# Completion wait for the normalised-row stores carried from the output-projection stage into the routing stage

A Trainium2 kernel in raw Bass, reviewed for correctness before it was run.

## The reference

~~~python
import math
import jax
import jax.numpy as jnp
from jax import lax
import numpy as np
D_MODEL = 1024
BATCH = 1
SEQ = 1024
DEPTH = 1
D_SSM = D_MODEL // 2
SSM_GROUP = 16
N_SSM_GROUPS = D_SSM // SSM_GROUP
SSM_STATE = 64
HEAD_DIM = 64
D_ATTN = D_MODEL - D_SSM
N_HEADS = D_ATTN // HEAD_DIM
N_KV_HEADS = 2
GQA = N_HEADS // N_KV_HEADS
D_KV = N_KV_HEADS * HEAD_DIM
D_IN = D_SSM + D_ATTN + 6 * D_KV + 3 * N_HEADS
CMP_BLOCK = 32
CMP_STRIDE = 16
SEL_BLOCK = 64
SEL_TOPK = 16
N_LOCAL_BLOCKS = 2
WINDOW = 512
Q_BLOCK = 128
N_BUCKETS = 32
MAX_DISTANCE = 128
N_GROUPS = 4
EXPERTS_PER_GROUP = 8
TOPK_EXPERT = 2
D_EXPERT = D_MODEL // 4
EPS = 1e-6
NEG = -1e30
BIG = 1e9
kernel_name = 'hymba_s5_nsa_hier_moe_block'
def _rmsnorm(x, g):
    x32 = x.astype(jnp.float32)
    y = x32 * lax.rsqrt(jnp.mean(x32 * x32, axis=-1, keepdims=True) + EPS)
    return (y * g.astype(jnp.float32)).astype(x.dtype)
def _t5_bucket(dist):
    n = jnp.maximum(dist, 0)
    max_exact = N_BUCKETS // 2
    nf = jnp.maximum(n, 1).astype(jnp.float32)
    large = max_exact + (jnp.log(nf / max_exact) / math.log(MAX_DISTANCE / max_exact)
                         * (N_BUCKETS - max_exact)).astype(jnp.int32)
    large = jnp.minimum(large, N_BUCKETS - 1)
    return jnp.where(n < max_exact, n, large)
def _masked_softmax(s, valid):
    p = jax.nn.softmax(jnp.where(valid, s, NEG), axis=-1)
    return jnp.where(valid, p, 0.0)
def _s5_mixer(u, a_re, a_im, b_re, b_im, c_re, c_im, d, log_dt, w_glu):
    bsz, seq, _ = u.shape
    f32 = jnp.float32
    u32 = u.astype(f32).reshape(bsz, seq, N_SSM_GROUPS, SSM_GROUP)
    lam = lax.complex(a_re.astype(f32), a_im.astype(f32))
    dt = jnp.exp(log_dt.astype(f32))[:, None]
    lam_bar = jnp.exp(lam * dt)
    b = lax.complex(b_re.astype(f32), b_im.astype(f32))
    b_bar = ((lam_bar - 1.0) / lam)[..., None] * b
    c = lax.complex(c_re.astype(f32), c_im.astype(f32))
    bu = jnp.einsum('blgh,gph->blgp', u32, b_bar)
    a = jnp.broadcast_to(lam_bar, bu.shape)
    def combine(left, right):
        a1, b1 = left
        a2, b2 = right
        return a1 * a2, a2 * b1 + b2
    _, states = lax.associative_scan(combine, (a, bu), axis=1)
    y = jnp.real(jnp.einsum('blgp,ghp->blgh', states, c)) + d.astype(f32) * u32
    y = jax.nn.gelu(y.reshape(bsz, seq, D_SSM)).astype(u.dtype)
    ya, yb = jnp.split(y @ w_glu, 2, axis=-1)
    return ya * jax.nn.sigmoid(yb)
def _nsa_mixer(q, k_cmp, v_cmp, k_sel, v_sel, k_win, v_win, gates,
               cmp_pos, cmp_w1, cmp_w2, rel_bias):
    f32 = jnp.float32
    bsz, seq = q.shape[:2]
    dtype = q.dtype
    scale = HEAD_DIM ** -0.5
    q = q.reshape(bsz, seq, N_KV_HEADS, GQA, HEAD_DIM)
    kvs = [a.reshape(bsz, seq, N_KV_HEADS, HEAD_DIM) for a in (k_cmp, v_cmp, k_sel, v_sel, k_win, v_win)]
    k_cmp, v_cmp, k_sel, v_sel, k_win, v_win = kvs
    bias_tab = rel_bias.astype(f32).reshape(N_BUCKETS, N_KV_HEADS, GQA)
    t = jnp.arange(seq)
    n_cmp = (seq - CMP_BLOCK) // CMP_STRIDE + 1
    cidx = np.arange(n_cmp)[:, None] * CMP_STRIDE + np.arange(CMP_BLOCK)[None, :]
    def compress(kv, i):
        blocks = kv[:, cidx] + cmp_pos[i][None, None, :, None, :]
        hid = jax.nn.gelu(jnp.einsum('bnlhd,lde->bnhe', blocks, cmp_w1[i]))
        return jnp.einsum('bnhe,ef->bnhf', hid, cmp_w2[i])
    kc = compress(k_cmp, 0)
    vc = compress(v_cmp, 1)
    cmp_end = jnp.asarray(cidx[:, -1])
    dist_c = t[:, None] - cmp_end[None, :]
    valid_c = dist_c >= 0
    bias_c = bias_tab[_t5_bucket(dist_c)].transpose(2, 3, 0, 1)
    s_c = jnp.einsum('bthgd,bnhd->bhgtn', q, kc).astype(f32) * scale + bias_c
    p_c = _masked_softmax(s_c, valid_c)
    o_cmp = jnp.einsum('bhgtn,bnhd->bthgd', p_c.astype(dtype), vc)
    n_sel = seq // SEL_BLOCK
    cs = np.arange(n_cmp)[:, None] * CMP_STRIDE
    ss = np.arange(n_sel)[None, :] * SEL_BLOCK
    overlap = np.clip(np.minimum(cs + CMP_BLOCK, ss + SEL_BLOCK) - np.maximum(cs, ss), 0, None) / CMP_BLOCK
    overlap = jnp.asarray(overlap, dtype=f32)
    imp = jnp.einsum('bhgtn,nj->bhtj', p_c, overlap)
    j = jnp.arange(n_sel)[None, :]
    blk_t = (t // SEL_BLOCK)[:, None]
    forced = (j == 0) | ((j <= blk_t) & (j > blk_t - N_LOCAL_BLOCKS))
    future = j > blk_t
    imp = jnp.where(forced, BIG, jnp.where(future, -BIG, imp))
    n_top = min(SEL_TOPK, n_sel)
    _, sel_idx = lax.top_k(imp, n_top)
    k_blk = k_sel.reshape(bsz, n_sel, SEL_BLOCK, N_KV_HEADS, HEAD_DIM).transpose(0, 3, 1, 2, 4)
    v_blk = v_sel.reshape(bsz, n_sel, SEL_BLOCK, N_KV_HEADS, HEAD_DIM).transpose(0, 3, 1, 2, 4)
    pad = ((0, 0), (WINDOW, 0), (0, 0), (0, 0))
    k_win_p = jnp.pad(k_win, pad)
    v_win_p = jnp.pad(v_win, pad)
    bi = jnp.arange(bsz)[:, None, None, None]
    hi = jnp.arange(N_KV_HEADS)[None, :, None, None]
    inner = jnp.arange(SEL_BLOCK)
    win_off = jnp.arange(Q_BLOCK + WINDOW) - WINDOW
    n_sk = n_top * SEL_BLOCK
    def query_block(c):
        t0 = c * Q_BLOCK
        tq = t0 + jnp.arange(Q_BLOCK)
        qc = lax.dynamic_slice_in_dim(q, t0, Q_BLOCK, axis=1)
        ic = lax.dynamic_slice_in_dim(sel_idx, t0, Q_BLOCK, axis=2)
        ks = k_blk[bi, hi, ic].reshape(bsz, N_KV_HEADS, Q_BLOCK, n_sk, HEAD_DIM)
        vs = v_blk[bi, hi, ic].reshape(bsz, N_KV_HEADS, Q_BLOCK, n_sk, HEAD_DIM)
        pos_s = (ic[..., None] * SEL_BLOCK + inner).reshape(bsz, N_KV_HEADS, Q_BLOCK, n_sk)
        dist_s = tq[None, None, :, None] - pos_s
        bias_s = jnp.moveaxis(bias_tab[_t5_bucket(dist_s), hi], -1, 2)
        s_s = jnp.einsum('bqhgd,bhqsd->bhgqs', qc, ks).astype(f32) * scale + bias_s
        p_s = _masked_softmax(s_s, (dist_s >= 0)[:, :, None])
        o_s = jnp.einsum('bhgqs,bhqsd->bqhgd', p_s.astype(dtype), vs)
        kw = lax.dynamic_slice_in_dim(k_win_p, t0, Q_BLOCK + WINDOW, axis=1)
        vw = lax.dynamic_slice_in_dim(v_win_p, t0, Q_BLOCK + WINDOW, axis=1)
        pos_w = t0 + win_off
        dist_w = tq[:, None] - pos_w[None, :]
        valid_w = (dist_w >= 0) & (dist_w < WINDOW) & (pos_w[None, :] >= 0)
        bias_w = bias_tab[_t5_bucket(dist_w)].transpose(2, 3, 0, 1)
        s_w = jnp.einsum('bqhgd,bkhd->bhgqk', qc, kw).astype(f32) * scale + bias_w
        p_w = _masked_softmax(s_w, valid_w)
        o_w = jnp.einsum('bhgqk,bkhd->bqhgd', p_w.astype(dtype), vw)
        return o_s, o_w
    o_sel, o_win = lax.map(query_block, jnp.arange(seq // Q_BLOCK))
    def unblock(o):
        return jnp.moveaxis(o, 0, 1).reshape(bsz, seq, N_KV_HEADS, GQA, HEAD_DIM)
    g = jax.nn.sigmoid(gates.astype(f32)).reshape(bsz, seq, N_KV_HEADS, GQA, 3).astype(dtype)
    o = g[..., 0:1] * o_cmp + g[..., 1:2] * unblock(o_sel) + g[..., 2:3] * unblock(o_win)
    return o.reshape(bsz, seq, D_ATTN)
def _hier_moe(h, rg_w, rg_b, re_w, re_b, w_gate, w_up, w_down):
    f32 = jnp.float32
    bsz, seq, d = h.shape
    ht = h.reshape(-1, d)
    pg = jax.nn.softmax((ht @ rg_w + rg_b).astype(f32), axis=-1)
    g_val, g_idx = lax.top_k(pg, 1)
    le = (jnp.einsum('td,ode->toe', ht, re_w) + re_b).astype(f32)
    le = jnp.take_along_axis(le, g_idx[:, :, None], axis=1)[:, 0]
    pe = jax.nn.softmax(le, axis=-1)
    e_val, e_idx = lax.top_k(pe, TOPK_EXPERT)
    e_val = e_val / jnp.sum(e_val, axis=-1, keepdims=True)
    w = g_val * e_val
    coef = jnp.sum(jax.nn.one_hot(e_idx, EXPERTS_PER_GROUP, dtype=f32) * w[..., None], axis=1)
    out = jnp.zeros_like(ht)
    for o in range(N_GROUPS):
        c_o = jnp.where(g_idx == o, coef, 0.0).astype(h.dtype)
        hid = jax.nn.silu(jnp.einsum('td,edf->tef', ht, w_gate[o])) * jnp.einsum('td,edf->tef', ht, w_up[o])
        out = out + jnp.einsum('tef,efd->td', hid * c_o[:, :, None], w_down[o])
    return out.reshape(bsz, seq, d)
def setup_inputs(seed: int = 0) -> dict:
    key = jax.random.key(seed)
    ks = jax.random.split(key, 28)
    def nrm(k, shape, scale):
        return scale * jax.random.normal(k, shape, dtype=jnp.float32)
    L = DEPTH
    G, P, H = N_SSM_GROUPS, SSM_STATE, SSM_GROUP
    return {
        'x': nrm(ks[0], (BATCH, SEQ, D_MODEL), 1.0),
        'norm1_g': 1.0 + nrm(ks[1], (L, D_MODEL), 0.02),
        'norm2_g': 1.0 + nrm(ks[2], (L, D_MODEL), 0.02),
        'final_g': 1.0 + nrm(ks[3], (D_MODEL,), 0.02),
        'w_in': nrm(ks[4], (L, D_MODEL, D_IN), D_MODEL ** -0.5),
        'w_out': nrm(ks[5], (L, D_SSM + D_ATTN, D_MODEL), (D_SSM + D_ATTN) ** -0.5),
        'ssm_a_re': -0.5 + nrm(ks[6], (L, G, P), 0.01),
        'ssm_a_im': math.pi * jnp.arange(P, dtype=jnp.float32)[None, None, :] + nrm(ks[7], (L, G, P), 0.01),
        'ssm_b_re': nrm(ks[8], (L, G, P, H), (0.5 / H) ** 0.5),
        'ssm_b_im': nrm(ks[9], (L, G, P, H), (0.5 / H) ** 0.5),
        'ssm_c_re': nrm(ks[10], (L, G, H, P), (0.5 / P) ** 0.5),
        'ssm_c_im': nrm(ks[11], (L, G, H, P), (0.5 / P) ** 0.5),
        'ssm_d': nrm(ks[12], (L, G, H), 1.0),
        'ssm_log_dt': jax.random.uniform(ks[13], (L, G), dtype=jnp.float32,
                                         minval=math.log(1e-3), maxval=math.log(1e-1)),
        'ssm_w_glu': nrm(ks[14], (L, D_SSM, 2 * D_SSM), D_SSM ** -0.5),
        'cmp_pos': nrm(ks[15], (L, 2, CMP_BLOCK, HEAD_DIM), 0.02),
        'cmp_w1': nrm(ks[16], (L, 2, CMP_BLOCK, HEAD_DIM, HEAD_DIM), (CMP_BLOCK * HEAD_DIM) ** -0.5),
        'cmp_w2': nrm(ks[17], (L, 2, HEAD_DIM, HEAD_DIM), HEAD_DIM ** -0.5),
        'rel_bias': nrm(ks[18], (N_BUCKETS, N_HEADS), 0.5),
        'router_g_w': nrm(ks[19], (L, D_MODEL, N_GROUPS), D_MODEL ** -0.5),
        'router_g_b': nrm(ks[20], (L, N_GROUPS), 0.01),
        'router_e_w': nrm(ks[21], (L, N_GROUPS, D_MODEL, EXPERTS_PER_GROUP), D_MODEL ** -0.5),
        'router_e_b': nrm(ks[22], (L, N_GROUPS, EXPERTS_PER_GROUP), 0.01),
        'exp_w_gate': nrm(ks[23], (L, N_GROUPS, EXPERTS_PER_GROUP, D_MODEL, D_EXPERT), D_MODEL ** -0.5),
        'exp_w_up': nrm(ks[24], (L, N_GROUPS, EXPERTS_PER_GROUP, D_MODEL, D_EXPERT), D_MODEL ** -0.5),
        'exp_w_down': nrm(ks[25], (L, N_GROUPS, EXPERTS_PER_GROUP, D_EXPERT, D_MODEL), D_EXPERT ** -0.5),
    }
def reference(x, norm1_g, norm2_g, final_g, w_in, w_out, ssm_a_re, ssm_a_im, ssm_b_re, ssm_b_im,
              ssm_c_re, ssm_c_im, ssm_d, ssm_log_dt, ssm_w_glu, cmp_pos, cmp_w1, cmp_w2, rel_bias,
              router_g_w, router_g_b, router_e_w, router_e_b, exp_w_gate, exp_w_up, exp_w_down):
    o_q = D_SSM
    o_kv = D_SSM + D_ATTN
    o_g = o_kv + 6 * D_KV
    for l in range(DEPTH):
        h = _rmsnorm(x, norm1_g[l])
        z = h @ w_in[l]
        u_ssm = z[..., :o_q]
        q = z[..., o_q:o_kv]
        k_cmp, v_cmp, k_sel, v_sel, k_win, v_win = jnp.split(z[..., o_kv:o_g], 6, axis=-1)
        gates = z[..., o_g:]
        y_ssm = _s5_mixer(u_ssm, ssm_a_re[l], ssm_a_im[l], ssm_b_re[l], ssm_b_im[l],
                          ssm_c_re[l], ssm_c_im[l], ssm_d[l], ssm_log_dt[l], ssm_w_glu[l])
        y_attn = _nsa_mixer(q, k_cmp, v_cmp, k_sel, v_sel, k_win, v_win, gates,
                            cmp_pos[l], cmp_w1[l], cmp_w2[l], rel_bias)
        x = x + jnp.concatenate([y_ssm, y_attn], axis=-1) @ w_out[l]
        h = _rmsnorm(x, norm2_g[l])
        x = x + _hier_moe(h, router_g_w[l], router_g_b[l], router_e_w[l], router_e_b[l],
                          exp_w_gate[l], exp_w_up[l], exp_w_down[l])
    return _rmsnorm(x, final_g)
_drawn_inputs = setup_inputs
def setup_inputs(seed=0):
    import zlib
    import numpy as np
    out = dict(_drawn_inputs(seed))
    spreads = {}
    factors = {'norm1_g': 2.764,
     'final_g': 9.041,
     'ssm_a_re': 64.0,
     'cmp_pos': 10.549,
     'router_g_b': 20.438,
     'router_e_b': 14.583,
     'norm2_g': 3.429,
     'ssm_a_im': 3.291,
     'ssm_b_re': 4.794,
     'ssm_b_im': 4.429,
     'ssm_c_re': 4.357,
     'ssm_c_im': 4.263,
     'ssm_log_dt': 3.47}
    for name, (base, spread) in spreads.items():
        noise = np.random.default_rng([zlib.crc32(name.encode()), seed]).standard_normal(out[name].shape)
        drawn = base * np.exp(spread * noise) if base else spread * noise
        out[name] = jnp.asarray(drawn.astype(out[name].dtype))
    for name, factor in factors.items():
        out[name] = (out[name] * factor).astype(out[name].dtype)
    return out
~~~

## The kernel before

This version passed the check below.

Parts that the change does not touch are left out, as marked.

~~~python
from contextlib import ExitStack
import numpy as np
import concourse.bass as bass
from concourse import mybir
F32 = mybir.dt.float32
BF16 = mybir.dt.bfloat16
I32 = mybir.dt.int32
U32 = mybir.dt.uint32
ALU = mybir.AluOpType
ACT = mybir.ActivationFunctionType
AX = mybir.AxisListType
P = 128
T = 1024
D = 1024
NT = T // P
KD = D // P
EPS = 1e-6
MASKED = -1e30
GROUPS, GH, STATE, STEPS = 32, 16, 64, 8
GL = GROUPS // 2
CHUNKS = T // STEPS
HEADS, KV, HD = 8, 2, 64
GQA = HEADS // KV
CMP_BLOCK, CMP_STRIDE, WINDOW = 32, 16, 512
NCMP = (T - CMP_BLOCK) // CMP_STRIDE + 1
BUCKETS, MAX_DIST = 32, 128
NEAR = 2 * P
O_KV, O_GATE, D_IN = 1024, 1792, 1816
NG, EPG, E, DE = 4, 8, 32, 256
SLOT_TILES_EXTRA = 15
DUMMY = 2 * T
NEAR_W = NEAR + P
NC = NCMP + 1
CMP_TM = NC + 8 * (NT - 1)
CMP_Y = CMP_TM + 7
# ... lines 36 to 92 left out
def stage_project(nc, d, m, psum, sem, sb):
# ... lines 94 to 114 left out
    root_done = sem("root_done")
    ss_done, inverse_done, xn_ready = sem("ss_done"), sem("inverse_done"), [sem("xn_even_ready"), sem("xn_odd_ready")]
    t_done, t_out = sem("t_done"), sem("t_out")
    w_loaded, w_used = [sem("w_even"), sem("w_odd")], sem("w_used")
# ... lines 119 to 141 left out
    with nc.Block() as block:
# ... lines 143 to 182 left out
        def _(act):
            act.wait_ge(consts_in, 32)
            for q in range(NT // 2 + 1):
# ... lines 186 to 192 left out
                if q:
                    i = 2 * q - 1
                    act.wait_ge(inverse_done, q)
                    nc.scalar.mul(xbuf[:, i % 4], xbuf[:, i % 4], rstd[:, i:i + 1]).then_inc(xn_ready[1], 1)
            for k, (kind, load, n, half, dst) in enumerate(jobs):
                bank = psum[4 + k % 4]
# ... lines 199 to 225 left out
        def _(pe):
            pe.wait_ge(consts_in, 32)
            for i in range(NT):
                pe.wait_ge(xn_ready[i % 2], i // 2 + 1)
                for half in range(2):
                    n = 2 * i + half
# ... lines 232 to 263 left out
        def _(dve):
            chain = Chain(dve, chain_s)
            V = nc.vector
            def normalise(q):
# ... lines 268 to 270 left out
                dve.sem_inc(inverse_done, 1)
                V.tensor_scalar(xbuf[:, i % 4], xbuf[:, i % 4], rstd[:, i:i + 1], None, ALU.mult).then_inc(xn_ready[0], 1)
            dve.wait_ge(consts_in, 32)
            normalise(0)
# ... lines 275 to 284 left out
def inverse_root(nc, chain, out, root, ss, t):
    V = nc.vector
# ... lines 287 to 294 left out
def s5_parameters(nc, dve, chain, m, s5, bri, cri, tmp, psum, s5_in, raw_t, exp_in, exp_out):
    V = nc.vector
# ... lines 297 to 419 left out
def stage_s5(nc, d, m, psum, sem, sb):
    V = nc.vector
# ... lines 422 to 645 left out
def stage_compress(nc, d, m, psum, sem, sb):
    V = nc.vector
    near_cols, cmp_cols = NEAR_W, CMP_STRIDE * CMP_Y
    rows_d = nc.dram_tensor("bias_rows", (HEADS, near_cols + cmp_cols), F32, kind="Internal").ap()
# ... lines 650 to 850 left out
def stage_attend(nc, d, m, psum, sem, sb):
    V = nc.vector
# ... lines 853 to 942 left out
                ins.then_inc(qk_done, 1)
            def transposes(k):
                pe.wait_ge(e_done, exps[k + 1])
                for r in range(first_round[k], first_round[k + 1]):
                    if r >= 2:
                        pe.wait_ge(t_out[r % 2], (r - 2) // 2 + 1)
                    item, n0, w = rounds[r]
                    if item is None:
                        pe.wait_ge(o_ready, n0 + 1)
                    for n in range(w):
                        src = m["oacc"][:, n0, n * P:n * P + P] if item is None else prob[:, k % 2, (n0 + n) * P:(n0 + n + 1) * P]
                        ins = nc.tensor.transpose(psum[4 + r % 2][:, n * P:n * P + P], src, m["ident"])
                    ins.then_inc(t_done, 1)
            def outputs(k):
                c, h, brs = items[k]
                for r in of_item[k][-2:]:
                    pe.wait_ge(t_out[r % 2], r // 2 + 1)
                if h == 0 and c >= 1:
                    pe.wait_ge(o_out, 2 * c)
                at = 0
                for br in brs:
                    vals = m["vs"] if br == 0 else m["vw"]
                    b = blocks(c, br)
                    for n, kb in enumerate(b):
                        ins = nc.tensor.matmul(psum[6 + br][:, h * HD:h * HD + HD], pt[:, k % 2, at * P:at * P + P],
                                               vals[:, kb, (h // GQA) * HD:(h // GQA) * HD + HD], start=n == 0, stop=n == len(b) - 1)
                        at += 1
                ins.then_inc(pv_done, 1)
            scores(0)
            for k in range(len(items)):
                if k + 1 < len(items):
                    scores(k + 1)
                transposes(k)
                if k >= 1:
                    outputs(k - 1)
            outputs(len(items) - 1)
            r = len(rounds) - 1
            pe.wait_ge(o_ready, NT)
            pe.wait_ge(t_out[r % 2], (r - 2) // 2 + 1)
            for n in range(4):
                ins = nc.tensor.transpose(psum[4 + r % 2][:, n * P:n * P + P], m["oacc"][:, NT - 1, n * P:n * P + P], m["ident"])
            ins.then_inc(t_done, 1)
        @block.vector
        def _(dve):
            chain = Chain(dve, chain_s)
            def biased(k):
                c, h, brs = items[k]
                n = len(blocks(c, brs[0])) * P
                s = scores_at[k % 2].rearrange("p (j n) -> p j n", j=len(brs))[:, :, 0:n]
                w = min(NEAR, n)
                dve.wait_ge(qk_done, k + 1)
                chain.note(V.tensor_tensor(s[:, :, n - w:n], s[:, :, n - w:n], bc(m["near"][:, h, NEAR - w:NEAR], len(brs), 1), ALU.add))
                if brs == (1,) and c >= WINDOW // P:
                    chain.note(V.tensor_tensor(s[:, 0, 0:P], s[:, 0, 0:P], m["far"], ALU.add))
                chain.sync()
                if k >= 2:
                    dve.wait_ge(e_done, exps[k - 1])
                V.tensor_reduce(nmax[:, k % 2, 0:len(brs)], s, axis=AX.X, op=ALU.max, negate=True).then_inc(max_done, 1)
            biased(0)
            for k in range(len(items)):
                if k + 1 < len(items):
                    biased(k + 1)
                for r in range(first_round[k], first_round[k + 1]):
                    if r % 2 == 1:
                        evict(dve, V.tensor_copy, r)
                if k and last_of_tile[k - 1]:
                    mix(nc, dve, chain, m, psum, items[k - 1][0], k, pv_done, sums, coef, tmp, o_out, o_ready)
            mix(nc, dve, chain, m, psum, NT - 1, len(items), pv_done, sums, coef, tmp, o_out, o_ready)
            if (len(rounds) - 1) % 2:
                evict(dve, V.tensor_copy, len(rounds) - 1)
def psum_pair(psum, n):
    a = psum[n]
    return bass.AP(tensor=a.tensor, offset=a.offset, ap=[list(a.ap[0]), [1, 1024]])
def mix(nc, dve, chain, m, psum, c, products, pv_done, sums, coef, tmp, o_out, o_ready):
    V = nc.vector
    heads = "p (h e) -> p h e"
    dve.wait_ge(pv_done, products)
    chain(V.reciprocal(coef[:], sums[:, :, c]))
    gates = m["gates"][:, c].rearrange("p (h b) -> p b h", b=3)
    chain(V.tensor_tensor(coef[:], coef[:], gates[:, 1:3], ALU.mult))
    if c >= 1:
        dve.wait_ge(o_ready, c)
    for br in range(2):
        V.tensor_tensor(tmp[:, br].rearrange(heads, h=HEADS), psum[6 + br].rearrange(heads, h=HEADS),
                        bc(coef[:, br], HD, 2), ALU.mult).then_inc(o_out, 1)
def stage_out(nc, d, m, psum, sem, sb):
    V = nc.vector
    xn = sb("xn2", [P, 2, D])
    h2t = sb("h2t", [P, 2, KD, P])
    junk = sb("junk", [P, D])
    ss = sb("ss2", [P, NT])
    root = sb("root2", [P, NT])
    rstd = sb("rstd2", [P, NT])
    newton = sb("newton2", [P, 2])
    o_done, x_done, ss_done, root_done = sem("o_done"), sem("x1_done"), sem("ss2_done"), sem("root2_done")
    xn_ready, stored = sem("xn2_ready"), [sem("xn_even_stored"), sem("xn_odd_stored")]
    t_done, t_out, l_done, l_out = sem("t2_done"), sem("t2_out"), sem("l_done"), sem("l_out")
    chain_s = sem("out_chain")
    xn_rows = m["xn_rows"].rearrange("(i p) n -> i p n", p=P)
    with nc.Block() as block:
        @block.sync
        def _(sp):
            for i in range(NT):
                sp.wait_ge(xn_ready, i + 1)
                sp.dma_start(xn_rows[i], xn[:, i % 2]).then_inc(stored[i % 2], 16)
                if i < UN:
                    load_down(nc, d, m, sp, i, i)
                elif i < UN + 2:
                    load_gate_up(nc, d, m, sp, i - 2, i - 2)
            sp.wait_ge(o_done, 2 * NT)
            for b in range(2):
                load_gate_up(nc, d, m, sp, b, b)
            for k in range(2):
                sp.wait_ge(stored[k], 16 * NT // 2)
        @block.scalar
        def _(act):
            for i in range(NT):
                act.wait_ge(x_done, 2 * i + 2)
                nc.scalar.activation(junk[:], m["x1"][:, i], ACT.Square, accum_out=ss[:, i:i + 1]).then_inc(ss_done, 1)
                act.wait_ge(ss_done, i + 1)
                nc.scalar.activation(root[:, i:i + 1], ss[:, i:i + 1], ACT.Sqrt, bias=m["eps"], scale=1.0 / D
                                     ).then_inc(root_done, 1)
        @block.tensor
        def _(pe):
            def project(i, half):
                n = 2 * i + half
                if n >= 4:
                    pe.wait_ge(x_done, n - 3)
                for k in range(KD):
                    src = m["ys"][:, k] if k < 4 else m["at"][:, k - 4]
                    ins = nc.tensor.matmul(psum[n % 4], src[:, i * P:i * P + P],
                                           m["wout"][:, k, half * 512:half * 512 + 512], start=k == 0, stop=k == KD - 1)
                ins.then_inc(o_done, 1)
            def transposes(i):
                pe.wait_ge(x_done, 2 * i + 2)
                for half in range(2):
                    n = 2 * i + half
                    if n >= 2:
                        pe.wait_ge(t_out, n - 1)
                    for k in range(4):
                        src = m["x1"][:, i, :].rearrange("p (q k) -> p k q", k=KD)[:, 4 * half + k]
                        ins = nc.tensor.transpose(psum[4 + half][:, k * P:k * P + P], src, m["ident"])
                    ins.then_inc(t_done, 1)
            def route(i):
                pe.wait_ge(t_out, 2 * i + 2)
                if i >= 2:
                    pe.wait_ge(l_out, i - 1)
                for k in range(KD):
                    ins = nc.tensor.matmul(psum[6 + i % 2][:, 0:NG + E], h2t[:, i % 2, k], m["rw"][:, k],
                                           start=k == 0, stop=k == KD - 1)
                ins.then_inc(l_done, 1)
            pe.wait_ge(m["wout_in"], 16)
            pe.wait_ge(m["r_in"], 16 * 8)
            project(0, 0)
            project(0, 1)
            for i in range(NT):
                if i + 1 < NT:
                    project(i + 1, 0)
                transposes(i)
                if i + 1 < NT:
                    project(i + 1, 1)
                route(i)
        @block.vector
        def _(dve):
            chain = Chain(dve, chain_s)
            dve.wait_ge(m["x_in"], 16)
            dve.wait_ge(m["r_in"], 16 * 8)
            def residual(i, half):
                n = 2 * i + half
                dve.wait_ge(o_done, n + 1)
                dst = m["x1"][:, i, half * 512:half * 512 + 512]
                V.tensor_tensor(dst, dst, psum[n % 4], ALU.add).then_inc(x_done, 1)
            def normalise(i):
                inverse_root(nc, chain, rstd[:, i:i + 1], root[:, i:i + 1], ss[:, i:i + 1], newton)
                if i >= 2:
                    dve.wait_ge(stored[i % 2], 16 * (i // 2))
                V.tensor_scalar(xn[:, i % 2], m["x1"][:, i], rstd[:, i:i + 1], None, ALU.mult).then_inc(xn_ready, 1)
            def logits(i):
                dve.wait_ge(l_done, i + 1)
                V.scalar_tensor_tensor(m["logits"][:, i], psum[6 + i % 2][:, 0:NG + E], rstd[:, i:i + 1], m["rb"][:],
                                       ALU.mult, ALU.add).then_inc(l_out, 1)
            def transposed(i):
                if i >= 2:
                    dve.wait_ge(l_done, i - 1)
                for half in range(2):
                    dve.wait_ge(t_done, 2 * i + half + 1)
                    V.tensor_tensor(h2t[:, i % 2, 4 * half:4 * half + 4], psum[4 + half].rearrange("p (k q) -> p k q", k=4),
                                    bc(m["g2"][:, 4 * half:4 * half + 4], P, 2), ALU.mult).then_inc(t_out, 1)
            residual(0, 0)
            residual(0, 1)
            for i in range(NT):
                if i + 1 < NT:
                    dve.wait_ge(root_done, i + 1)
                    normalise(i)
                    residual(i + 1, 0)
                    transposed(i)
                    residual(i + 1, 1)
                else:
                    transposed(i)
                    dve.wait_ge(root_done, i + 1)
                    normalise(i)
                logits(i)
            dve.wait_ge(l_out, NT)
def stage_route(nc, d, m, psum, sem, sb):
    V = nc.vector
    tiles = E + SLOT_TILES_EXTRA
    s1 = {n: sb("r_" + n, [P, NT]) for n in "gmax gsum l1 l2 x inv ms".split()}
    gsel = sb("gsel", [P, NT, NG])
    gt = sb("gt", [P, NT, NG])
    le = sb("le", [P, NT, EPG])
    lt = sb("lt", [P, NT, EPG])
    lw = sb("lw", [P, NT, NG, EPG])
    oh = sb("oh", [P, 2, NT, EPG])
    pick = sb("pick", [P, 2, NT, E])
    sel = sb("sel", [P, NT, E])
    cum = sb("cum", [P, NT + 1, E])
    cnt = sb("cnt", [P, E])
    pos = sb("pos", [P, NT, E])
    over = sb("over_t", [P, E, 7])
    nov = sb("nov", [P, E])
    ovend = sb("ovend", [P, E])
    ovbase = sb("ovbase", [P, E])
    prod = sb("prod", [P, NT, E])
    ch = {n: sb("c_" + n, [P, 2, NT]) for n in "pos eid base m t val".split()}
    cm = sb("cm", [P, 2 * NT, 7])
    ovt = sb("ovt", [P, 16, E])
    ovid = sb("ovid", [P, 16])
    row_hot = sb("row_hot", [P, 2 * NT, P])
    tile_hot = sb("tile_hot", [P, 2 * NT, tiles])
    list_f = sb("list_f", [P, tiles])
    chain_s, exp_in, exp_out = sem("route_chain"), sem("r_exp_in"), sem("r_exp_out")
    zeroed, fg_in = sem("xg_zeroed"), sem("fg_in")
    cum_ready, pos_done, hot_ready, list_done = sem("cum_ready"), sem("pos_done"), sem("hot_ready"), sem("list_done")
    with nc.Block() as block:
        @block.gpsimd
        def _(gp):
            nc.gpsimd.memset(m["xg"][:], 0.0).then_inc(zeroed, 1)
            gp.wait_ge(zeroed, 1)
        @block.sync
        def _(sp):
            sp.dma_start(m["fg"][:], bc(d["final_g"], P, 0)).then_inc(fg_in, 16)
            sp.wait_ge(fg_in, 16)
        @block.scalar
        def _(act):
            act.wait_ge(exp_in, 1)
            nc.scalar.activation(gt[:], gt[:], ACT.Exp).then_inc(exp_out, 1)
            nc.scalar.activation(s1["x"][:], s1["x"][:], ACT.Exp).then_inc(exp_out, 1)
        @block.tensor
        def _(pe):
            pe.wait_ge(cum_ready, 1)
            flat = "p i e -> p (i e)"
            nc.tensor.matmul(psum[0][:, 0:NT * E], m["before"], sel[:].rearrange(flat), start=True, stop=False)
            nc.tensor.matmul(psum[0][:, 0:NT * E], m["ones"], cum[:, 0:NT].rearrange(flat), start=False, stop=True)
            nc.tensor.matmul(psum[1][:, 0:E], m["ones"], cum[:, NT], start=True, stop=True).then_inc(pos_done, 1)
            for n in range(2 * NT):
                if n % NT == 0:
                    pe.wait_ge(hot_ready, n // NT + 1)
                ins = nc.tensor.matmul(psum[2][:, 0:tiles], row_hot[:, n], tile_hot[:, n],
                                       start=n == 0, stop=n == 2 * NT - 1)
            ins.then_inc(list_done, 1)
        @block.vector
        def _(dve):
            chain = Chain(dve, chain_s)
            def tt(o, a, b, op):
                chain(V.tensor_tensor(o, a, b, op))
            def ts(o, a, s, op, s2=None, op2=None):
                chain(V.tensor_scalar(o, a, s, s2, op) if op2 is None else V.tensor_scalar(o, a, s, s2, op, op2))
            def reduce(o, a, op):
                chain(V.tensor_reduce(o, a, axis=AX.X, op=op))
            def top(o, l, t, n, best):
                reduce(best, l, ALU.max)
                tt(t, l, bc(best, n, 2), ALU.is_equal)
                tt(t, t, bc(m["first8"][:, 0:n], NT, 1), ALU.mult)
                reduce(s1["ms"][:], t, ALU.max)
                tt(o, t, bc(s1["ms"][:], n, 2), ALU.is_equal)
            lg = m["logits"][:, :, 0:NG]
            lx = m["logits"][:, :, NG:].rearrange("p i (g e) -> p i g e", g=NG)
            top(gsel[:], lg, gt[:], NG, s1["gmax"][:])
            tt(lw[:], lx, bc(gsel[:], EPG, 3), ALU.mult)
            reduce(le[:], lw[:].rearrange("p i g e -> p i e g"), ALU.add)
            top(oh[:, 0], le[:], lt[:], EPG, s1["l1"][:])
            ts(lt[:], oh[:, 0], MASKED, ALU.mult)
            tt(le[:], le[:], lt[:], ALU.add)
            top(oh[:, 1], le[:], lt[:], EPG, s1["l2"][:])
            tt(gt[:], lg, bc(s1["gmax"][:], NG, 2), ALU.subtract)
            tt(s1["x"][:], s1["l2"][:], s1["l1"][:], ALU.subtract)
            dve.sem_inc(exp_in, 1)
            for k in range(2):
                tt(pick[:, k].rearrange("p i (g e) -> p i g e", g=NG), bc(gsel[:], EPG, 3), bc(oh[:, k], NG, 2), ALU.mult)
            tt(sel[:], pick[:, 0], pick[:, 1], ALU.add)
            chain(V.memset(cum[:, 0], 0.0))
            for i in range(NT):
                tt(cum[:, i + 1], cum[:, i], sel[:, i], ALU.add)
            dve.sem_inc(cum_ready, 1)
            dve.wait_ge(exp_out, 2)
            reduce(s1["gsum"][:], gt[:], ALU.add)
            ts(s1["inv"][:], s1["x"][:], 1.0, ALU.add)
            tt(s1["inv"][:], s1["inv"][:], s1["gsum"][:], ALU.mult)
            chain(V.reciprocal(m["coef"][:, :, 0], s1["inv"][:]))
            tt(m["coef"][:, :, 1], m["coef"][:, :, 0], s1["x"][:], ALU.mult)
            dve.wait_ge(pos_done, 1)
            chain(V.tensor_copy(pos[:].rearrange("p i e -> p (i e)"), psum[0][:, 0:NT * E]))
            chain(V.tensor_copy(cnt[:], psum[1][:, 0:E]))
            tt(over[:], bc(cnt[:], 7, 2), bc(m["over"][:, 0:7], E, 1), ALU.is_gt)
            reduce(nov[:], over[:], ALU.add)
            chain(V.tensor_tensor_scan(ovend[:], m["ones"][:, 0:E], nov[:], 0.0, ALU.mult, ALU.add))
            tt(ovbase[:], ovend[:], nov[:], ALU.subtract)
            ts(ovbase[:], ovbase[:], float(E - 1), ALU.add)
            for name, src in (("pos", None), ("eid", m["row"][:, 0:E]), ("base", ovbase[:])):
                for k in range(2):
                    tt(prod[:], pick[:, k], pos[:] if src is None else bc(src, NT, 1), ALU.mult)
                    reduce(ch[name][:, k], prod[:], ALU.add)
            flat = "p k i -> p (k i)"
            c = {n: t[:].rearrange(flat) for n, t in ch.items()}
            tt(cm[:], bc(c["pos"], 7, 2), bc(m["over"][:, 0:7], 2 * NT, 1), ALU.is_ge)
            reduce(c["m"], cm[:], ALU.add)
            ts(c["t"], c["m"], float(-P), ALU.mult)
            tt(c["pos"], c["pos"], c["t"], ALU.add)
            tt(c["base"], c["base"], c["m"], ALU.add)
            tt(c["base"], c["base"], c["eid"], ALU.subtract)
            ts(c["t"], c["m"], 0.5, ALU.is_gt)
            tt(c["base"], c["base"], c["t"], ALU.mult)
            tt(c["eid"], c["eid"], c["base"], ALU.add)
            chain.note(V.tensor_scalar(ch["val"][:, 0], m["pair"], -float(DUMMY), None, ALU.add))
            ts(ch["val"][:, 1], m["pair"], 1.0 - DUMMY, ALU.add)
            tt(tile_hot[:], bc(c["eid"], tiles, 2), bc(m["row"][:, 0:tiles], 2 * NT, 1), ALU.is_equal)
            tt(tile_hot[:], tile_hot[:], bc(c["val"], tiles, 2), ALU.mult)
            for k in range(2):
                tt(row_hot[:, k * NT:k * NT + NT], bc(ch["pos"][:, k], P, 2), bc(m["row"], NT, 1), ALU.is_equal)
                dve.sem_inc(hot_ready, 1)
            tt(ovt[:], bc(ovend[:], 16, 1), bc(m["row"][:, 0:16], E, 2), ALU.is_le)
            reduce(ovid[:], ovt[:], ALU.add)
            ts(ovid[:], ovid[:], float(E - 1), ALU.min)
            chain(V.tensor_copy(ovid[:, 15:16], ovend[:, E - 1:E]))
            chain(V.tensor_copy(m["ovid"], ovid[:]))
            dve.wait_ge(list_done, 1)
            ts(list_f[:], psum[2][:, 0:tiles], float(DUMMY), ALU.add)
            chain(V.tensor_copy(m["dst"], list_f[:]))
            ts(m["tok"], m["dst"], 1, ALU.arith_shift_right)
UN = 4
# ... lines 1283 to 1289 left out
def stage_experts(nc, d, m, psum, sem, sb):
    V = nc.vector
# ... lines 1292 to 1302 left out
    x_in = [sem(f"e_x{n}") for n in range(UN)]
    stored = [sem(f"e_st{n}") for n in range(2)]
    limits = []
    def gather(gp, n, b, col):
# ... lines 1307 to 1311 left out
    def scatter(gp, n, p, col):
# ... lines 1313 to 1317 left out
        nc.gpsimd.indirect_dma_start(m["y_rows"], bass.IndirectOffsetOnAxis(dst[:, p:p + 1], 0), y[:, p], None,
                                     bounds_check=limits[1], oob_is_err=False).then_inc(stored[p], 16)
    def pe_x(pe, n, b, wait):
        for half in range(2):
# ... lines 1322 to 1354 left out
    def act_y(act, n, p, wait):
        act.wait_ge(s["y_done"], n + 1)
        if wait is not None:
            act.wait_ge(stored[p], wait)
        nc.scalar.copy(y[:, p, 0:512], psum[6]).then_inc(s["y_act"], 1)
    def dve_x(dve, n, p):
# ... lines 1361 to 1367 left out
    def dve_y(dve, n, p, wait):
        dve.wait_ge(s["y_done"], n + 1)
        if wait is not None:
            dve.wait_ge(stored[p], wait)
        V.tensor_copy(y[:, p, 512:], psum[7]).then_inc(s["y_dve"], 1)
    groups = E // UN
# ... lines 1374 to 1393 left out
    with nc.Block() as block:
# ... lines 1395 to 1411 left out
        def _(gp):
# ... lines 1413 to 1429 left out
            def over(k):
                for p in range(2):
                    gp.wait_ge(stored[p], 16 * E // 2)
                gather(gp, k + E, 0, k + E)
                scatter(gp, k + E, 0, k + E)
                gp.wait_ge(stored[0], 16 * k + 8 * E + 16)
            tiles_over(gp, over)
            for p in range(2):
                gp.wait_ge(stored[p], 16 * E // 2)
        @block.tensor
        def _(pe):
# ... lines 1441 to 1498 left out
def stage_final(nc, d, m, psum, sem, sb, out):
    V = nc.vector
# ... lines 1501 to 1504 left out
    root = sb("root3", [P, NT])
    rstd = sb("rstd3", [P, NT])
    newton = sb("newton3", [P, 2])
    y_in = [sem(f"y_in{n}") for n in range(3)]
    x_done, ss_done, root_done, o_done, stored = sem("x2_done"), sem("ss3_done"), sem("root3_done"), sem("o_done3"), [sem("out_even"), sem("out_odd")]
    inverse_done, scaled, last_done = sem("inverse_done3"), sem("scaled"), sem("last_done")
    chain_s = sem("final_chain")
    rows = m["y_rows"].rearrange("(i p k) n -> i p k n", p=P, k=2)
    out_rows = out[0].rearrange("(i p) n -> i p n", p=P)
    def scale(i):
        nc.scalar.wait_ge(inverse_done, i + 1)
        nc.scalar.mul(m["x1"][:, i], m["x1"][:, i], rstd[:, i:i + 1]).then_inc(scaled, 1)
    def store(i):
        if i == NT - 1:
            nc.scalar.wait_ge(last_done, 1)
        else:
            nc.scalar.wait_ge(o_done, i + 1)
        nc.scalar.dma_start(out_rows[i], o[:, i % 2]).then_inc(stored[i % 2], 16)
    with nc.Block() as block:
        @block.sync
        def _(sp):
            for i in range(NT):
                if i >= 3:
                    sp.wait_ge(x_done, i - 2)
                sp.dma_start(yt[:, i % 3], rows[i]).then_inc(y_in[i % 3], 16)
        @block.scalar
        def _(act):
            for i in range(NT):
                act.wait_ge(x_done, i + 1)
                nc.scalar.activation(junk[:], m["x1"][:, i], ACT.Square, accum_out=ss[:, i:i + 1]).then_inc(ss_done, 1)
                act.wait_ge(ss_done, i + 1)
                nc.scalar.activation(root[:, i:i + 1], ss[:, i:i + 1], ACT.Sqrt, bias=m["eps"], scale=1.0 / D
                                     ).then_inc(root_done, 1)
                if i >= 1:
                    scale(i - 1)
                if i >= 2:
                    store(i - 2)
            store(NT - 2)
            store(NT - 1)
            for k in range(2):
                act.wait_ge(stored[k], 16 * NT // 2)
        @block.gpsimd
        def _(gp):
            for i in range(NT - 1):
                gp.wait_ge(scaled, i + 1)
                if i >= 2:
                    gp.wait_ge(stored[i % 2], 16 * (i // 2))
                nc.gpsimd.tensor_tensor(o[:, i % 2], m["x1"][:, i], m["fg"][:], ALU.mult).then_inc(o_done, 1)
        @block.vector
        def _(dve):
            chain = Chain(dve, chain_s)
            def add(i):
                x, c = m["x1"][:, i], m["coef"][:, i]
                dve.wait_ge(y_in[i % 3], 16 * (i // 3 + 1))
                chain(V.scalar_tensor_tensor(x, yt[:, i % 3, 0], c[:, 0:1], x, ALU.mult, ALU.add))
                V.scalar_tensor_tensor(x, yt[:, i % 3, 1], c[:, 1:2], x, ALU.mult, ALU.add).then_inc(x_done, 1)
            add(0)
            for i in range(NT):
                if i + 1 < NT:
                    add(i + 1)
                dve.wait_ge(root_done, i + 1)
                inverse_root(nc, chain, rstd[:, i:i + 1], root[:, i:i + 1], ss[:, i:i + 1], newton)
                dve.sem_inc(inverse_done, 1)
            i = NT - 1
            dve.wait_ge(stored[i % 2], 16 * (i // 2))
            V.scalar_tensor_tensor(o[:, i % 2], m["x1"][:, i], rstd[:, i:i + 1], m["fg"][:], ALU.mult, ALU.mult
                                   ).then_inc(last_done, 1)
def build(nc, d, out, tap=None, upto=99):
    with ExitStack() as ctx:
        banks = ctx.enter_context(nc.psum_tensor("banks", [P, 8 * 512], F32))
        psum = [banks[:, i * 512:(i + 1) * 512] for i in range(8)]
        def sem(name):
            return ctx.enter_context(nc.semaphore(name))
        def allocator(stack):
            return lambda name, shape, dt=F32: stack.enter_context(nc.sbuf_tensor(name, shape, dt))
        def stage(fn, *args):
            with ExitStack() as own:
                fn(nc, d, m, psum, sem, allocator(own), *args)
                if tap:
                    tap(nc, m, fn.__name__)
        keep = allocator(ctx)
        consts, at, _ = constants()
        m = {"consts": keep("consts", [P, consts.shape[1]])}
        for name, (c0, w) in at.items():
            m[name] = m["consts"][:, c0:c0 + w]
        m["x1"] = keep("x1", [P, NT, D])
        m["g2"] = keep("g2", [P, KD])[:]
        m["logits"] = keep("logits", [P, NT, NG + E])
        m["coef"] = keep("coef", [P, NT, 2])
        m["ovid"] = keep("ovid_i", [P, 16], I32)[:]
        m["dst"] = keep("dst", [P, E + SLOT_TILES_EXTRA], I32)[:]
        m["tok"] = keep("tok", [P, E + SLOT_TILES_EXTRA], I32)[:]
        m["xn_rows"] = nc.dram_tensor("xn_rows", (T, D), F32, kind="Internal").ap()
        m["y_rows"] = nc.dram_tensor("y_rows", (2 * T, D), F32, kind="Internal").ap()
        m["wout_in"], m["x_in"], m["r_in"] = sem("wout_in"), sem("x_back_in"), sem("router_in")
        m["w_in"], m["wd_in"] = [sem(f"e_w{n}") for n in range(UN)], [sem(f"e_wd{n}") for n in range(UN)]
        with ExitStack() as most:
            shared = allocator(most)("shared", [P, 24 * 1024])
            used = 0
            def part(pattern, width, **sizes):
                nonlocal used
                used += width
                return shared[:, used - width:used].rearrange(pattern, **sizes)
            m["ys"] = part("p (b t) -> p b t", 4 * T, b=4)
            m["qt"] = part("p (b t) -> p b t", 4 * T, b=4)
            m["at"] = m["qt"]
            for name in ("kct", "vct"):
                m[name] = part("p t -> p t", T)
            for name in ("ksz", "kwz"):
                m[name] = part("p (v t) -> p v t", KV * T, v=KV)
            for name in ("vs", "vw"):
                m[name] = part("p (i n) -> p i n", NT * P, i=NT)
            before = used
            m["u"] = part("p (g n) -> p g n", GROUPS * STEPS * GH, g=GROUPS)
            m["m1t"] = part("p (r g n) -> p r g n", 2 * GL * STEPS * GH, r=2, g=GL)
            used = before
            m["near"] = part("p (h k) -> p h k", HEADS * NEAR, h=HEADS)
            m["oacc"] = part("p (i n) -> p i n", NT * 512, i=NT)
            m["wgu"] = shared[:, 0:before].rearrange("p (b k n) -> p b k n", b=UN, k=KD)
            m["wd"] = shared[:, before:].rearrange("p (b k n) -> p b k n", b=UN, k=2)
            with ExitStack() as attn:
                m["gates"] = allocator(attn)("gates", [P, NT, 3 * HEADS])
                with ExitStack() as ssm:
                    keep = allocator(ssm)
                    m["turn"] = keep("turn", [P, 2, GL, CHUNKS])
                    m["rho"] = keep("rho", [P, GL])
                    m["bbar"] = keep("bbar", [P, 2, GL, GH])
                    m["m2"] = keep("m2", [P, 2, GL, (STEPS + 1) * GH])
                    stage(stage_project)
                    if upto > 1:
                        stage(stage_s5)
                keep = allocator(attn)
                m["wout"] = keep("wout", [P, KD, D])
                if upto > 2:
                    stage(stage_compress)
                m["rw"] = keep("rw", [P, KD, NG + E])
                m["rb"] = keep("rb", [P, NG + E])
                if upto > 3:
                    stage(stage_attend)
                if upto > 4:
                    stage(stage_out)
            m["xg"] = allocator(most)("xg", [P, UN, D])
            m["fg"] = allocator(most)("fg", [P, D])
            if upto > 5:
                stage(stage_route)
            if upto > 6:
                stage(stage_experts)
            if upto > 7:
                stage(stage_final, out)
INPUTS = ['x', 'norm1_g', 'norm2_g', 'final_g', 'w_in', 'w_out', 'ssm_a_re', 'ssm_a_im', 'ssm_b_re', 'ssm_b_im',
          'ssm_c_re', 'ssm_c_im', 'ssm_d', 'ssm_log_dt', 'ssm_w_glu', 'cmp_pos', 'cmp_w1', 'cmp_w2', 'rel_bias',
          'router_g_w', 'router_g_b', 'router_e_w', 'router_e_b', 'exp_w_gate', 'exp_w_up', 'exp_w_down']
def kernel(**inputs):
    import concourse.bacc as bacc
    from concourse.bass_utils import run_bass_kernel_spmd
    nc = bacc.Bacc("TRN2", target_bir_lowering=False, num_devices=1)
    consts, _, tables = constants()
    given = {name: np.ascontiguousarray(inputs[name]) for name in INPUTS}
    given |= {"consts": consts, "tables": tables}
    arrays = {f"in_{name}": a for name, a in given.items()}
    d = {name: nc.dram_tensor(f"in_{name}", a.shape, F32, kind="ExternalInput").ap() for name, a in given.items()}
    out = nc.dram_tensor("out_0", (1, T, D), F32, kind="ExternalOutput").ap()
    build(nc, d, out)
    result = run_bass_kernel_spmd(nc, [arrays], core_ids=[0])
    return result.results[0]["out_0"]
~~~

## The change

The output stage stores eight tiles of normalised rows to `xn_rows` in DRAM, and only the expert gathers read them. Instead of holding the end of `stage_out` until the last stores complete, the kernel makes the two store semaphores long-lived as `m["xn_stored"]` and lets the sync engine wait for them inside `stage_route`. The fixed completion time of the last two stores then overlaps the routing arithmetic. The gathers in `stage_experts` still start only after the rows have landed.

~~~diff
--- before.py
+++ after.py
@@ -1034,9 +1034,9 @@
     root = sb("root2", [P, NT])
     rstd = sb("rstd2", [P, NT])
     newton = sb("newton2", [P, 2])
     o_done, x_done, ss_done, root_done = sem("o_done"), sem("x1_done"), sem("ss2_done"), sem("root2_done")
-    xn_ready, stored = sem("xn2_ready"), [sem("xn_even_stored"), sem("xn_odd_stored")]
+    xn_ready, stored = sem("xn2_ready"), m["xn_stored"]
     t_done, t_out, l_done, l_out = sem("t2_done"), sem("t2_out"), sem("l_done"), sem("l_out")
     chain_s = sem("out_chain")
     xn_rows = m["xn_rows"].rearrange("(i p) n -> i p n", p=P)
     with nc.Block() as block:
@@ -1051,10 +1051,8 @@
                     load_gate_up(nc, d, m, sp, i - 2, i - 2)
             sp.wait_ge(o_done, 2 * NT)
             for b in range(2):
                 load_gate_up(nc, d, m, sp, b, b)
-            for k in range(2):
-                sp.wait_ge(stored[k], 16 * NT // 2)
         @block.scalar
         def _(act):
             for i in range(NT):
                 act.wait_ge(x_done, 2 * i + 2)
@@ -1181,8 +1179,10 @@
         @block.sync
         def _(sp):
             sp.dma_start(m["fg"][:], bc(d["final_g"], P, 0)).then_inc(fg_in, 16)
             sp.wait_ge(fg_in, 16)
+            for k in range(2):
+                sp.wait_ge(m["xn_stored"][k], 16 * NT // 2)
         @block.scalar
         def _(act):
             act.wait_ge(exp_in, 1)
             nc.scalar.activation(gt[:], gt[:], ACT.Exp).then_inc(exp_out, 1)
@@ -1596,8 +1596,9 @@
         m["tok"] = keep("tok", [P, E + SLOT_TILES_EXTRA], I32)[:]
         m["xn_rows"] = nc.dram_tensor("xn_rows", (T, D), F32, kind="Internal").ap()
         m["y_rows"] = nc.dram_tensor("y_rows", (2 * T, D), F32, kind="Internal").ap()
         m["wout_in"], m["x_in"], m["r_in"] = sem("wout_in"), sem("x_back_in"), sem("router_in")
+        m["xn_stored"] = [sem("xn_even_stored"), sem("xn_odd_stored")]
         m["w_in"], m["wd_in"] = [sem(f"e_w{n}") for n in range(UN)], [sem(f"e_wd{n}") for n in range(UN)]
         with ExitStack() as most:
             shared = allocator(most)("shared", [P, 24 * 1024])
             used = 0
~~~

## The check

The check is the build for the chip, then a run in the instruction-level simulator with its race detector on. The run must end, and the outputs must be finite and agree with the reference within bounds. The ways it can end:

A. it passes
B. a data race: two accesses to the same memory (SBUF, PSUM or DRAM) that nothing orders, a PSUM bank conflict among them
C. a semaphore race: a wait that different increments can meet, or an increment or clear that is not ordered with a wait and can change what the wait sees
D. deadlock or hang: instructions wait on each other for ever, whether the build finds the cycle, the simulator stops, or the run times out
E. NaN or inf turns up in an output or on the way
F. wrong values: finite, but they differ from the reference by more than the check allows
G. a read of memory that was never written or still holds another tile's data, or an access out of bounds
H. the build refuses the kernel: no space, an operand or instruction that the hardware rules do not allow, or a check of the builder such as low-precision accumulation
I. the chip stops the program with an error

## The review, before the run

**Semaphores.** `stored` has the same two names, and both versions allocate it from `ctx`, so the change only moves the allocation. Each parity gets four stores of 16, which is 64 = `16 * NT // 2`. Each has one producer queue and rising thresholds. In `stage_out`, DVE waits for `16 * (i // 2)` from i = 2, so its last thresholds are 48 on each parity. The new SP waits ask for 64. No wait is unreachable and nothing clears the semaphore. Safe.

**DRAM `xn_rows`.** The only readers are the gathers in `stage_experts`. SP waits for 64 on both parities before the routing block ends, so the ordering into the next block is the same as before, one block later. Safe.

**Weights and PSUM.** The last two `load_gate_up` calls still follow `sp.wait_ge(o_done, 2 * NT)`. Their own semaphores cover completion. No bank assignment changes. Safe.

**SBUF source of the stores.** The removed lines also held `xn` alive until its last readers had finished. `xn2` is allocated from the `own` stack in `stage`, so its bytes return when `stage_out` returns. At that point the DVE waits prove stores 0 to 5 complete. Stores 6 (`xn[:, 0]`) and 7 (`xn[:, 1]`) may still be reading. Store 7 is issued near the very end, because for i = 7 `normalise(i)` comes after `transposed(i)`.

The question is what reuses those bytes. Count bytes per partition from the end of `shared`, with stack allocation and little padding.

In the attention scope:
- `gates` takes 768, reaching 768.
- `wout` takes 32768, reaching 33536.
- `rw` takes 1152 and `rb` takes 144, reaching 34832.
- `xn2` takes 8192 and spans 34832 to 43024. Slot 1 begins at 38928.

After `attn` closes:
- `xg` takes 16384 and `fg` takes 4096, reaching 20480. Both fall on old `gates` and `wout` bytes, clear of `xn2`.
- `s1` through `lt` reach about 21472, `lw` 22496, `oh` 23008, `pick` 25056, `sel` 26080 and `cum` 27232.
- `cnt`, `pos`, `over`, `nov`, `ovend` and `ovbase` reach 29664, and `prod` reaches 30688.
- `ch` reaches 31072, `cm` 31520, `ovt` 33568 and `ovid` 33632.
- `row_hot` takes 8192 and spans 33632 to 41824.
- `tile_hot` takes 16 × 47 × 4 = 3008 and spans 41824 to 44832.

So `tile_hot` covers the tail of `xn[:, 1]`, and `row_hot` covers nearly all the rest of both slots. Padding to 32 or 64 bytes moves these by a few hundred bytes and does not separate them.

DVE writes `tile_hot` first, in `tt(tile_hot[:], bc(c["eid"], tiles, 2), ..., ALU.is_equal)`, and `row_hot` afterwards. Before that, DVE in `stage_route` waits on `exp_out` (from ACT), `pos_done` (from PE) and its own chain. ACT waits only on `exp_in` and PE on `cum_ready`, both of which come from DVE. None of these passes through SP.

The new `sp.wait_ge(m["xn_stored"][k], 16 * NT // 2)` binds SP alone, in parallel with DVE inside the same block. The boundary between blocks orders the issue of these SP stores, not their completion. The Trainium skill's page "DMA: Bandwidth & Descriptors" says only the full semaphore increment shows that a transfer is done. The kernel itself supports this reading, since stages end with explicit waits such as `sp.wait_ge(fg_in, 16)`.

The result is a write against an unfinished DMA read with no ordering between them. By time the stores probably finish first, because dozens of chained DVE operations precede `tile_hot`. Values would then be right, but a detector that follows ordering should still report the pair.

**Shapes, dtypes, numerics.** Unchanged.

**Least trust:** the DVE writes of `tile_hot` and `row_hot` over the freed `xn2`, against stores 7 and 6. A DVE wait on both semaphores at 64 before the first of these writes would close it, as would keeping `xn2` allocated through routing.

Chances: A 10, B 84, C 2, D 1, E 0, F 1, G 1, H 1, I 0.

Forecast: B.

## The result

The version failed with a data race.

~~~text
RaceCondition: Single-core race (core 0)
WRITE(tile_hot) without proper synchronization with prior op READ(xn2) that updates xn_odd_stored to 64, but this WRITE only waited on xn_odd_stored >= 48. The prior op is SDMA packets on HWDGE queue of SP (qSPDynamicHW) engines 0,1,2,3,4,5,6,7,8,9,10,11,12,13,14,15 (#75 on engine 0).
Prior Instruction I-5740 :  SP DMACopy wait:S[xn2_ready]>=8 out=[dt.float32@xn_rows_set+917504:[[1024, 128], [1, 1024]]] in=[dt.float32@xn2_set+1024:[[2048, 128], [1, 1024]]] queue=qSPDynamicHW mode=Copy oob_is_err=True cce_op=AluOpType.bypass single_packet=False ant_dge_precooked=True  update:S[xn_odd_stored]+=16
Current Instruction I-6485 : DVE TensorTensor wait:S[route_chain]>=68 out=[dt.float32@tile_hot_set:[[752, 128], [1, 752]]] in=[dt.float32@c_eid_set:[[16, 128], [1, 16], [0, 47]], dt.float32@consts_set+640:[[794, 128], [0, 16], [1, 47]]] op=AluOpType.is_equal  update:S[route_chain]++1
~~~

## The repair

A later version passed the same check. Against the failing version:

~~~diff
--- before.py
+++ after.py
@@ -1154,19 +1154,19 @@
     pick = sb("pick", [P, 2, NT, E])
     sel = sb("sel", [P, NT, E])
     cum = sb("cum", [P, NT + 1, E])
     cnt = sb("cnt", [P, E])
     pos = sb("pos", [P, NT, E])
     over = sb("over_t", [P, E, 7])
     nov = sb("nov", [P, E])
     ovend = sb("ovend", [P, E])
     ovbase = sb("ovbase", [P, E])
-    prod = sb("prod", [P, NT, E])
+    prod = sb("prod", [P, 2, NT, E])
     ch = {n: sb("c_" + n, [P, 2, NT]) for n in "pos eid base m t val".split()}
     cm = sb("cm", [P, 2 * NT, 7])
     ovt = sb("ovt", [P, 16, E])
     ovid = sb("ovid", [P, 16])
     row_hot = sb("row_hot", [P, 2 * NT, P])
     tile_hot = sb("tile_hot", [P, 2 * NT, tiles])
     list_f = sb("list_f", [P, tiles])
     chain_s, exp_in, exp_out = sem("route_chain"), sem("r_exp_in"), sem("r_exp_out")
     zeroed, fg_in = sem("xg_zeroed"), sem("fg_in")
@@ -1189,20 +1189,20 @@
             nc.scalar.activation(s1["x"][:], s1["x"][:], ACT.Exp).then_inc(exp_out, 1)
         @block.tensor
         def _(pe):
             pe.wait_ge(cum_ready, 1)
             flat = "p i e -> p (i e)"
             nc.tensor.matmul(psum[0][:, 0:NT * E], m["before"], sel[:].rearrange(flat), start=True, stop=False)
             nc.tensor.matmul(psum[0][:, 0:NT * E], m["ones"], cum[:, 0:NT].rearrange(flat), start=False, stop=True)
             nc.tensor.matmul(psum[1][:, 0:E], m["ones"], cum[:, NT], start=True, stop=True).then_inc(pos_done, 1)
             for n in range(2 * NT):
-                if n % NT == 0:
-                    pe.wait_ge(hot_ready, n // NT + 1)
+                if n % 4 == 0:
+                    pe.wait_ge(hot_ready, n // 4 + 1)
                 ins = nc.tensor.matmul(psum[2][:, 0:tiles], row_hot[:, n], tile_hot[:, n],
                                        start=n == 0, stop=n == 2 * NT - 1)
             ins.then_inc(list_done, 1)
         @block.vector
         def _(dve):
             chain = Chain(dve, chain_s)
             def tt(o, a, b, op):
                 chain(V.tensor_tensor(o, a, b, op))
             def ts(o, a, s, op, s2=None, op2=None):
@@ -1243,39 +1243,40 @@
             dve.wait_ge(pos_done, 1)
             chain(V.tensor_copy(pos[:].rearrange("p i e -> p (i e)"), psum[0][:, 0:NT * E]))
             chain(V.tensor_copy(cnt[:], psum[1][:, 0:E]))
             tt(over[:], bc(cnt[:], 7, 2), bc(m["over"][:, 0:7], E, 1), ALU.is_gt)
             reduce(nov[:], over[:], ALU.add)
             chain(V.tensor_tensor_scan(ovend[:], m["ones"][:, 0:E], nov[:], 0.0, ALU.mult, ALU.add))
             tt(ovbase[:], ovend[:], nov[:], ALU.subtract)
             ts(ovbase[:], ovbase[:], float(E - 1), ALU.add)
             for name, src in (("pos", None), ("eid", m["row"][:, 0:E]), ("base", ovbase[:])):
-                for k in range(2):
-                    tt(prod[:], pick[:, k], pos[:] if src is None else bc(src, NT, 1), ALU.mult)
-                    reduce(ch[name][:, k], prod[:], ALU.add)
+                tt(prod[:], pick[:], bc(pos[:], 2, 1) if src is None else bc(bc(src, NT, 1), 2, 1), ALU.mult)
+                reduce(ch[name][:], prod[:], ALU.add)
             flat = "p k i -> p (k i)"
             c = {n: t[:].rearrange(flat) for n, t in ch.items()}
             tt(cm[:], bc(c["pos"], 7, 2), bc(m["over"][:, 0:7], 2 * NT, 1), ALU.is_ge)
             reduce(c["m"], cm[:], ALU.add)
             ts(c["t"], c["m"], float(-P), ALU.mult)
             tt(c["pos"], c["pos"], c["t"], ALU.add)
             tt(c["base"], c["base"], c["m"], ALU.add)
             tt(c["base"], c["base"], c["eid"], ALU.subtract)
             ts(c["t"], c["m"], 0.5, ALU.is_gt)
             tt(c["base"], c["base"], c["t"], ALU.mult)
             tt(c["eid"], c["eid"], c["base"], ALU.add)
             chain.note(V.tensor_scalar(ch["val"][:, 0], m["pair"], -float(DUMMY), None, ALU.add))
             ts(ch["val"][:, 1], m["pair"], 1.0 - DUMMY, ALU.add)
+            for k in range(2):
+                dve.wait_ge(m["xn_stored"][k], 16 * NT // 2)
             tt(tile_hot[:], bc(c["eid"], tiles, 2), bc(m["row"][:, 0:tiles], 2 * NT, 1), ALU.is_equal)
             tt(tile_hot[:], tile_hot[:], bc(c["val"], tiles, 2), ALU.mult)
-            for k in range(2):
-                tt(row_hot[:, k * NT:k * NT + NT], bc(ch["pos"][:, k], P, 2), bc(m["row"], NT, 1), ALU.is_equal)
-                dve.sem_inc(hot_ready, 1)
+            for n in range(0, 2 * NT, 4):
+                V.tensor_tensor(row_hot[:, n:n + 4], bc(c["pos"][:, n:n + 4], P, 2), bc(m["row"], 4, 1), ALU.is_equal
+                                ).then_inc(hot_ready, 1)
             tt(ovt[:], bc(ovend[:], 16, 1), bc(m["row"][:, 0:16], E, 2), ALU.is_le)
             reduce(ovid[:], ovt[:], ALU.add)
             ts(ovid[:], ovid[:], float(E - 1), ALU.min)
             chain(V.tensor_copy(ovid[:, 15:16], ovend[:, E - 1:E]))
             chain(V.tensor_copy(m["ovid"], ovid[:]))
             dve.wait_ge(list_done, 1)
             ts(list_f[:], psum[2][:, 0:tiles], float(DUMMY), ALU.add)
             chain(V.tensor_copy(m["dst"], list_f[:]))
             ts(m["tok"], m["dst"], 1, ALU.arith_shift_right)
~~~

## Which parts matter

Each of these was run through the same check:

- only the part of the repair at lines 1163 to 1163 (from `prod = sb("prod", [P, NT, E])`) of the failing version: was refused by the build ("AssertionError: tensor_tensor free size mismatch: AP[0] has 512 elements per partition, AP[1] has 256 elements per partition /   line 1582, in stage: fn(nc, d, m, psum, sem, allocator(own), *args) /   line 1203, in stage_route: @block.vector")
- only the part of the repair at lines 1252 to 1254 (from `for k in range(2):`) of the failing version: was refused by the build ("AssertionError: tensor_tensor free size mismatch: AP[0] has 256 elements per partition, AP[1] has 512 elements per partition /   line 1581, in stage: fn(nc, d, m, psum, sem, allocator(own), *args) /   line 1203, in stage_route: @block.vector")
- only the part of the repair at lines 1268 to 1272 (from `tt(tile_hot[:], bc(c["eid"], tiles, 2), bc(m["row"][:, 0:tiles], 2 * N`) of the failing version: failed with a data race ("RaceCondition: Single-core race (core 0) / READ(row_hot) without proper synchronization with prior op WRITE(row_hot) which is DVE instruction #958, but this READ is only synchronized with DVE instructions through #957. / Prior Instruction I-6492 : DVE TensorTensor out=[dt.float32@row_hot_set+512:[[2048, 128], [1, 512]]] in=[dt.float32@c_pos_set+4:[[16, 128], [1, 4], [0, 128]], dt.float32@consts_set+640:[[794, 128], [0, 4], [1, 128]]] op=AluOpType.is_equal  update:S[hot_ready]++1")
- the repair without its part at lines 1163 to 1163 (from `prod = sb("prod", [P, NT, E])`) of the failing version: was refused by the build ("AssertionError: tensor_tensor free size mismatch: AP[0] has 256 elements per partition, AP[1] has 512 elements per partition /   line 1583, in stage: fn(nc, d, m, psum, sem, allocator(own), *args) /   line 1203, in stage_route: @block.vector")
- the repair without its part at lines 1198 to 1199 (from `if n % NT == 0:`) of the failing version: failed with a data race ("RaceCondition: Single-core race (core 0) / READ(row_hot) without proper synchronization with prior op WRITE(row_hot) which is DVE instruction #952, but this READ is only synchronized with DVE instructions through #951. / Prior Instruction I-6480 : DVE TensorTensor out=[dt.float32@row_hot_set+512:[[2048, 128], [1, 512]]] in=[dt.float32@c_pos_set+4:[[16, 128], [1, 4], [0, 128]], dt.float32@consts_set+640:[[794, 128], [0, 4], [1, 128]]] op=AluOpType.is_equal  update:S[hot_ready]++1")
- the repair without its part at lines 1252 to 1254 (from `for k in range(2):`) of the failing version: was refused by the build ("AssertionError: tensor_tensor free size mismatch: AP[0] has 512 elements per partition, AP[1] has 256 elements per partition /   line 1584, in stage: fn(nc, d, m, psum, sem, allocator(own), *args) /   line 1203, in stage_route: @block.vector")

## Why

**The fault.** In `stage_out` each tile is stored by `sp.dma_start(xn_rows[i], xn[:, i % 2]).then_inc(stored[i % 2], 16)`. Besides filling `xn_rows`, such a DMA reads the SBUF tensor `xn2`, which `stage` frees when `stage_out` returns. The removed lines, `sp.wait_ge(stored[k], 16 * NT // 2)` at the end of SP's program, kept the next stage from reusing those bytes before the last reads had finished. The change puts that wait into SP's program in `stage_route`, where it runs beside DVE and holds back no DVE write of that stage.

**What DVE still knows.** Each parity receives four increments of 16, reaching 64. DVE's last waits on them are in `normalise`: `dve.wait_ge(stored[i % 2], 16 * (i // 2))` asks for 48 at i = 6 (even) and 48 at i = 7 (odd). Stores 6 and 7 are therefore unproven when DVE enters `stage_route`.

**Which bytes meet.** Stack allocation after `shared`, counted in bytes per partition without padding:

- `gates`, `wout`, `rw` and `rb` fill 0 to 34832, so `xn2` is 34832 to 43024 and its odd slot begins at 38928.
- In `stage_route`, `row_hot` falls at 33632 to 41824 and `tile_hot` at 41824 to 44832.

The first write DVE makes there is `tt(tile_hot[:], ..., ALU.is_equal)`, on the tail of the odd slot.

The message agrees. The prior read starts at `xn2_set+1024`, the odd slot. It writes `xn_rows_set+917504`, which is 7 × 128 × 1024, so it is store 7. It raises `xn_odd_stored` to 64, while the write "only waited on xn_odd_stored >= 48". The write's own wait is only on `route_chain`.

**What removes it.** The repair adds, on DVE just before the first `tile_hot` write:

`for k in range(2):` / `dve.wait_ge(m["xn_stored"][k], 16 * NT // 2)`

All later `tile_hot` and `row_hot` writes follow in DVE's program. This is a true ordering of the write after the read, so it cures the fault.

The run with only lines 1268 to 1272 supports this. That part holds the waits, and the `xn2` report is gone. It fails instead on `row_hot`, because the same part splits the `row_hot` writes into four pieces with one `hot_ready` each. PE still waits only at `n % NT == 0`, so after `hot_ready` reaches 1 it reads rows 4 to 7, and the reported write begins at `row_hot_set+512`, row 4. Lines 1198 to 1199 supply the finer PE waits. Leaving them out brings back that same second race.

**What is unrelated.** Lines 1163 and 1252 to 1254 merge the two `prod` passes; each without the other is refused for mismatched sizes. Doubling `prod` moves `tile_hot` up by 1024 bytes, to 42848, still below 43024 by the same count, so by that count the layout does not cure the race. Lines 1198 to 1199 and the `row_hot` split belong to a separate change in how PE is fed.

**Smallest repair.** The two DVE waits alone in the failing version should suffice (not run).

**Not settled.** No run isolates either wait. By the layout, the even one protects `row_hot` against store 6, but the detector stopped at its first report. Addresses are counted, not printed. No run shows whether values would have been wrong.

## On a chip

It could do harm: if store 7 or store 6 were still reading `xn2` when DVE wrote, bytes of `tile_hot` or `row_hot` could go into `xn_rows`. The Trainium skill's DMA page says that only the full increment shows that all data has landed, and it names the completion semaphore as the ordering a kernel author has. Nothing shown measures whether the stores are ever that late; many chained DVE operations come first, but SP also issues weight loads ahead of those stores.

## The review in hindsight

The forecast was right. The deciding step was to ask what else the removed waits protected: "The removed lines also held `xn` alive until its last readers had finished." From there the review took DVE's last thresholds as 48, counted the stack layout, and found that `tile_hot` covers "the tail of `xn[:, 1]`" and is the first such write. The tool named exactly that pair and the values 48 and 64. The review's suggested cure, a DVE wait on both semaphores at 64, is what the repair adds before the first `tile_hot` write.

One estimate was not worked out: "By time the stores probably finish first". It counts the DVE work before `tile_hot` but not the `load_down` and `load_gate_up` calls that SP makes ahead of stores 6 and 7. The letter did not depend on it.

## What to carry to other kernels

A wait for a store's completion protects two things: the destination for later readers, and the source buffer for whoever writes those bytes next. When such a wait moves past the point where the source is freed, lay out the next stage's tensors over the old addresses and find the first write to each shared byte. When a compute engine makes that write, as DVE does here, it must itself be ordered after the store's completion, here by the full count; a wait on another engine in the same block does not give it that order unless it in turn waits on something that engine signals afterwards.
